# A change to a kernel

A Trainium2 kernel in Tile for eight cores. Each change is traced through the code before it is run; then its result is given, and at the end why.

## The inputs

From the reference program:

~~~python
D_MODEL = 1024
BATCH = 1
SEQ = 1024
DEPTH = 1
HEAD_DIM = 64
D_MIX = D_MODEL
SSM_GROUP = 16
SSM_WIDTH = D_MIX // 4
SSM_GROUPS = SSM_WIDTH // SSM_GROUP
SSM_STATE = 64
DSA_HEADS = (D_MIX - SSM_WIDTH) // (2 * HEAD_DIM)
FOX_HEADS = DSA_HEADS
DSA_WIDTH = DSA_HEADS * HEAD_DIM
FOX_WIDTH = FOX_HEADS * HEAD_DIM
DSA_PATTERNS = ((128, 1), (512, 4), (2048, 16))
DSA_BLOCK = 128
FOX_BLOCK = 128
D_FF = ((8 * D_MODEL // 3 + 255) // 256) * 256
IN_SIZES = (SSM_WIDTH, 3 * DSA_WIDTH, 3 * FOX_WIDTH, FOX_HEADS)
N_IN = sum(IN_SIZES)
RMS_EPS = 1e-6
kernel_name = 'hybrid_s5_dilated_fox_block'
_drawn_inputs = setup_float32
def setup_float32(seed: int = 0) -> dict:
    key = jax.random.key(0)
    ks = jax.random.split(key, 24)
    f32 = jnp.float32
    L, D, G, P, C = DEPTH, D_MODEL, SSM_GROUPS, SSM_STATE, SSM_GROUP
    def nrm(k, shape, scale):
        return jax.random.normal(k, shape, f32) * scale
    def gain(k, shape):
        return 1.0 + 0.02 * jax.random.normal(k, shape, f32)
    n_idx = jnp.arange(P, dtype=f32)
    return {
        'x': jax.random.normal(ks[0], (BATCH, SEQ, D), f32),
        'g_pre_mix': gain(ks[1], (L, D)),
        'w_in': nrm(ks[2], (L, D, N_IN), D ** -0.5),
        'b_f': 1.0 + 3.0 * jax.random.uniform(ks[3], (L, FOX_HEADS), f32),
        'ssm_log_dt': jax.random.uniform(ks[4], (L, G), f32, math.log(1e-3), math.log(1e-1)),
        'ssm_a_re': -0.5 + 0.01 * jax.random.normal(ks[5], (L, G, P), f32),
        'ssm_a_im': math.pi * n_idx + 0.01 * jax.random.normal(ks[6], (L, G, P), f32),
        'ssm_b_re': nrm(ks[7], (L, G, P, C), (2 * C) ** -0.5),
        'ssm_b_im': nrm(ks[8], (L, G, P, C), (2 * C) ** -0.5),
        'ssm_c_re': nrm(ks[9], (L, G, C, P), (2 * P) ** -0.5),
        'ssm_c_im': nrm(ks[10], (L, G, C, P), (2 * P) ** -0.5),
        'ssm_d': nrm(ks[11], (L, SSM_WIDTH), 1.0),
        'w_glu': nrm(ks[12], (L, SSM_WIDTH, SSM_WIDTH), SSM_WIDTH ** -0.5),
        'b_glu': nrm(ks[13], (L, SSM_WIDTH), 0.01),
        'g_mix': gain(ks[14], (L, D_MIX)),
        'w_out': nrm(ks[15], (L, D_MIX, D), D_MIX ** -0.5),
        'g_post_mix': gain(ks[16], (L, D)),
        'g_pre_ffn': gain(ks[17], (L, D)),
        'w_gate_up': nrm(ks[18], (L, D, 2 * D_FF), D ** -0.5),
        'w_down': nrm(ks[19], (L, D_FF, D), D_FF ** -0.5),
        'g_post_ffn': gain(ks[20], (L, D)),
    }
def setup_float32(seed=0):
    import zlib
    import numpy as np
    out = dict(_drawn_inputs(seed))
    spreads = {}
    factors = {'ssm_a_re': 8.0,
     'ssm_b_re': 3.358,
     'ssm_b_im': 3.402,
     'ssm_c_re': 3.332,
     'ssm_c_im': 3.374,
     'b_glu': 8.0,
     'g_mix': 3.541,
     'g_post_mix': 3.493,
     'g_pre_ffn': 3.466,
     'g_post_ffn': 5.126}
    for name, (base, spread) in spreads.items():
        noise = np.random.default_rng([zlib.crc32(name.encode()), seed]).standard_normal(out[name].shape)
        drawn = base * np.exp(spread * noise) if base else spread * noise
        out[name] = __import__('jax').numpy.asarray(drawn.astype(out[name].dtype))
    for name, factor in factors.items():
        out[name] = (out[name] * factor).astype(out[name].dtype)
    return out
def setup_inputs():
    return {k: jnp.asarray(v).astype(jnp.bfloat16) for k, v in setup_float32(0).items()}
~~~

## The kernel

This version passes the check below. Parts that the changes do not touch are left out, as marked.

~~~python
import math
import numpy as np
import concourse.bass as bass
import concourse.tile as tile
from concourse import mybir
from concourse.libnrt import PhysicalAddress, get_dma_mask_from_physical, logical_to_physical_core_id
ACT = mybir.ActivationFunctionType
ALU = mybir.AluOpType
AX = mybir.AxisListType
F32, BF16, F16 = mybir.dt.float32, mybir.dt.bfloat16, mybir.dt.float16
NEG = -60000.0
GROUPS = [list(range(8))]
def input_shard_spec():
    ax = ("core_a", "core_b", "hbm")
    return {
        "ssm_log_dt": (None, ax),
        "ssm_a_re": (None, ax, None),
        "ssm_a_im": (None, ax, None),
        "ssm_b_re": (None, ax, None, None),
        "ssm_b_im": (None, ax, None, None),
        "ssm_c_re": (None, ax, None, None),
        "ssm_c_im": (None, ax, None, None),
        "ssm_d": (None, ax),
    }
def _mask_value(kind, d):
    d = np.asarray(d)
    if kind == 1:
        return np.where(d >= 0, 0.0, NEG)
    c = ((d >= 0) & (d <= 128)).astype(np.float64)
    c += (d >= 0) & (d <= 512) & (d % 4 == 0)
    c += (d >= 0) & (d <= 2048) & (d % 16 == 0)
    return np.where(c > 0, np.log(np.maximum(c, 1)), NEG)
# ... lines 33 to 36 left out
        for par in range(2):
# ... lines 38 to 46 left out
def _core_scalars():
    t = np.zeros((8, 128, 16), np.float32)
    for c in range(8):
        par, pp = c % 2, (c // 2) % 2
        t[c, :, 0] = 0.125 * (par == 0)
        t[c, :, 1] = 0.125 * (par == 1)
        t[c, :, 2] = float(c // 4 == 1)
        t[c, :, 4 + c % 4] = 1.0
        t[c, :, 10 + 4 + pp] = 1.0
    return t
def _const_table():
    p = np.arange(128)[:, None]
    return np.concatenate([
        np.broadcast_to(np.arange(257)[None], (128, 257)),
        np.triu(np.ones((128, 128))),
        (p // 16 == 0), (p // 16 == 1)], 1).astype(np.float32)
def _peers(arm):
    rank = arm.logical % 8
    base = arm.logical - rank
    phys = [logical_to_physical_core_id(base + r, arm.node_id_4, trn_type="TRN2") for r in range(8)]
    assert phys[rank] == arm.pa.phys
    peers = []
    for q in phys:
        pa = PhysicalAddress.from_phys(q, node_id=arm.node_id_4)
        peers.append((pa, get_dma_mask_from_physical(arm.pa.phys, q)))
    return rank, peers
def _scatter_masks(peers):
    far = [e for e in range(16) if all(m >> e & 1 for _, m in peers)]
    near = [e for e in range(16) if e not in far]
    near_mask = sum(1 << e for e in near)
    out = []
    for _, m in peers:
        pool = near if m & near_mask == near_mask else far
        out.append(1 << pool.pop(0) | 1 << pool.pop(0))
    return out
def kernel(tc, ins, outs):
    nc = tc.nc
    V, S, G, PE, SY = nc.vector, nc.scalar, nc.gpsimd, nc.tensor, nc.sync
# ... lines 85 to 87 left out
    ident_d = nc.inline_tensor(np.eye(128, dtype=np.float16), name="ident_tab")
    const_d = nc.inline_tensor(_const_table(), name="const_tab")
# ... lines 90 to 92 left out
    with es:
        per = es.enter_context(tc.tile_pool(name="per", bufs=1))
        ps = es.enter_context(tc.tile_pool(name="ps", bufs=1, space=bass.MemoryType.PSUM))
        def psA(shape, dt=F32):
            return ps.tile(shape, dt, tag="a", bufs=4, name="psa")
        def psB(shape, dt=F32):
            return ps.tile(shape, dt, tag="b", bufs=2, name="psb")
        wg = per.tile([128, 8, 2816], BF16, name="wg")
        wu = per.tile([128, 8, 2816], BF16, name="wu")
        wo = per.tile([128, 8, 1024], BF16, name="wo")
        mask = per.tile([128, 3584], F16, name="mask")
        core = per.tile([128, 16], F32, name="core")
        ident16 = per.tile([128, 128], F16, name="ident16")
        ident = per.tile([128, 128], BF16, name="ident")
        gpo = per.tile([128, 1024], BF16, name="gpo")
        gpf = per.tile([128, 1024], BF16, name="gpf")
        gfo = per.tile([128, 1024], BF16, name="gfo")
        xo = per.tile([128, 1024], BF16, name="xo")
        xgp = per.tile([128, 1024], BF16, name="xgp")
        gm = per.tile([128, 8], BF16, name="gm")
        gmf = per.tile([128, 8], F32, name="gmf")
        wglu = per.tile([128, 2, 256], BF16, name="wglu")
        bglu = per.tile([128, 2], BF16, name="bglu")
        bgluf = per.tile([128, 2], F32, name="bgluf")
        eps = per.tile([128, 1], F32, name="eps")
        ones_b = per.tile([128, 1], BF16, name="ones_b")
        gR = per.tile([128, 2, 128], BF16, name="gR")
        yG = per.tile([128, 2, 128], BF16, name="yG")
        yA = per.tile([128, 4, 128], BF16, name="yA")
        yB = per.tile([128, 2, 128], BF16, name="yB")
        half = per.tile([128, 4], F32, name="half")
        hT = per.tile([128, 8, 1024], BF16, name="hT", tag="hw", bufs=1)
        T_ = mask[:, 0:1024]
# ... lines 126 to 128 left out
        sp = es.enter_context(tc.tile_pool(name="ssm", bufs=1))
        sc_c = tc.tile_pool(name="ssmc", bufs=1)
        sc = sc_c.__enter__()
        qkv_c = tc.tile_pool(name="qkv", bufs=1)
        qkv = qkv_c.__enter__()
        qa = qkv.tile([128, 1024], BF16, name="qa")
        ka = qkv.tile([128, 1024], BF16, name="ka")
        qb = qkv.tile([128, 512], BF16, name="qb")
        kb_ = qkv.tile([128, 1024], BF16, name="kb_")
        vab = qkv.tile([128, 8, 2, 65], BF16, name="vab")
        U = qkv.tile([128, 256], BF16, name="U")
        early = tc.tile_pool(name="early", bufs=1)
        ep = early.__enter__()
        W = ep.tile([128, 8, 418], BF16, name="W")
        wf6 = ep.tile([128, 8, 6], BF16, name="wf6")
        bf6 = ep.tile([128, 6], BF16, name="bf6")
        gpre = ep.tile([128, 8], BF16, name="gpre")
        ctab = sc.tile([128, 387], F32, name="ctab")
        ramp, tri, pm = ctab[:, 0:257], ctab[:, 257:385], ctab[:, 385:387]
        onesf = ep.tile([128, 128], F32, name="onesf")
        are = sc.tile([128, 1], BF16, name="are")
        aim = sc.tile([128, 1], BF16, name="aim")
        ldt = sc.tile([128, 1], BF16, name="ldt")
        bre = sc.tile([128, 16], BF16, name="bre")
        bim = sc.tile([128, 16], BF16, name="bim")
        cri = sc.tile([32, 2, 64], BF16, name="cri")
        cblk = sc.tile([32, 2, 128], BF16, name="cblk")
        dsk = sc.tile([128, 32], BF16, name="dsk")
        x2 = ins["x"][0]
        xv = x2.rearrange("(i p) d -> p i d", p=128)
        w_in = ins["w_in"][0].rearrange("(k p) n -> p k n", p=128)
        xp = [per.tile([128, 2, 1024], BF16, name="xp", tag="t4k", bufs=5) for _ in range(4)]
        x_t = [xp[i // 2][:, i % 2, :] for i in range(8)]
        def bc(ap, n=128):
            return ap.partition_broadcast(n).rearrange("p o f -> p (o f)")
        ms = tc.manual_schedule()
        ms.__enter__()
        def load_w(eng, j):
            eng.dma_start(W[:, :, j * 128:j * 128 + 64], w_in[:, :, bass.ds(qa0 + j * 384, 64)])
            eng.dma_start(W[:, :, j * 128 + 64:j * 128 + 128], w_in[:, :, bass.ds(qb0 + j * 384, 64)])
        SY.dma_start(xp[0][:, 0, :], xv[:, 0, :])
        for g in range(2):
            S.dma_start(ldt[g * 64:(g + 1) * 64, :], bc(ins["ssm_log_dt"][0:1, g:g + 1], 64))
        SY.dma_start(xp[0][:, 1, :], xv[:, 1, :])
        S.dma_start(aim[:], ins["ssm_a_im"][0].rearrange("g (p o) -> (g p) o", o=1))
        S.dma_start(ident16[:], ident_d[:, :])
        SY.dma_start(xp[1][:], xv[:, 2:4, :])
        S.dma_start(ctab[:], const_d[:, :])
# ... lines 177 to 182 left out
        G.dma_start(core[:], core_d[bass.ds(pidG, 1)].rearrange("o p f -> (o p) f"))
        G.dma_start(W[:, :, 386:418], w_in[:, :, bass.ds(pidG * 32, 32)])
        S.dma_start(gpre[:], ins["g_pre_mix"][0].rearrange("(k p) -> p k", p=128))
        S.dma_start(wf6[:], w_in[:, :, 2560:2566])
        G.dma_start(bf6[:], bc(ins["b_f"][0:1, :]))
        G.dma_start(are[:], ins["ssm_a_re"][0].rearrange("g (p o) -> (g p) o", o=1))
        SY.dma_start(xp[2][:], xv[:, 4:6, :])
        load_w(SY, 1)
        SY.dma_start(xp[3][:], xv[:, 6:8, :])
        load_w(SY, 0)
# ... lines 193 to 205 left out
        mi = SY.snap((pidS // 4) * 2 + pidS % 2)
# ... lines 207 to 215 left out
        wd_v = ins["w_down"][0].rearrange("(k p) n -> p k n", p=128)
        chunks = [(c * 512, 512) for c in range(5)] + [(2560, 256)]
        for ci, (c0, cw) in enumerate(chunks):
            SY.dma_start(wg[:, :, c0:c0 + cw], wgu_v[:, :, c0:c0 + cw])
            SY.dma_start(wu[:, :, c0:c0 + cw], wgu_v[:, :, 2816 + c0:2816 + c0 + cw])
        wd_t = {}
        ss = ep.tile([128, 8], F32, name="ss")
        lt = ep.tile([128, 8], F32, name="lt")
        rs = ep.tile([128, 8], F32, name="rs")
        fsb = ep.tile([128, 2, 8], F32, name="fsb")
        ur = ep.tile([128, 8, 32], BF16, name="ur")
        tq = ep.tile([128, 256], F32, name="tq")
        gpref = ep.tile([128, 8], F32, name="gpref")
        wsel = ep.tile([128, 8, 6], F32, name="wsel")
        wfs = ep.tile([128, 8, 2], F32, name="wfs")
        bsel = ep.tile([128, 6], F32, name="bsel")
        bfs = ep.tile([128, 2], F32, name="bfs")
        hh_, tp_, vp_ = {}, {}, {}
        def st(i):
            junk = ep.tile([128, 1024], BF16, name="junk", tag=f"junk{i % 2}", bufs=1)
            if i % 2:
                S.activation(junk[:], x_t[i], ACT.Square, accum_out=ss[:, i:i + 1])
            else:
                V.tensor_tensor_reduce(junk[:], x_t[i], x_t[i], 1.0, 0.0, ALU.mult, ALU.add, ss[:, i:i + 1])
        def rst(a):
            S.activation(lt[:, a:a + 2], ss[:, a:a + 2], ACT.Ln, bias=eps[:], scale=1.0 / 1024)
            S.activation(rs[:, a:a + 2], lt[:, a:a + 2], ACT.Exp, scale=-0.5)
            for i in (a, a + 1):
                hh_[i] = ep.tile([128, 1024], BF16, name="h", tag="h", bufs=4)
                V.tensor_scalar(hh_[i][:], x_t[i], rs[:, i:i + 1], None, ALU.mult)
        def tr(i):
            tp_[i] = psA([128, 8, 128], BF16)
            for k in range(8):
                PE.transpose(tp_[i][:, k, :], hh_[i][:, k * 128:(k + 1) * 128], ident[:])
        def ev(i):
            (V.tensor_copy if i % 2 else S.copy)(hT[:, :, i * 128:(i + 1) * 128], tp_[i][:])
        def vm(i):
            vp_[i] = psA([128, 162])
            for k in range(8):
                PE.matmul(vp_[i][:], hT[:, k, i * 128:(i + 1) * 128], W[:, k, 256:418], start=(k == 0), stop=(k == 7))
        def vv(i):
            vp = vp_[i]
            S.copy(vab[:, i, :, 0:64], vp[:, 0:128].rearrange("p (h c) -> p h c", h=2))
            V.tensor_tensor(fsb[:, :, i], vp[:, 128:130], bfs[:], ALU.add)
            V.tensor_copy(ur[:, i, :], vp[:, 130:162])
        def fsel():
            V.tensor_copy(gpref[:], gpre[:])
            for h in range(2):
                oh = core[:, 4 + 6 * h:10 + 6 * h]
                V.tensor_tensor(wsel[:], wf6[:], oh.unsqueeze(1).to_broadcast([128, 8, 6]), ALU.mult)
                V.tensor_reduce(wfs[:, :, h], wsel[:], AX.X, ALU.add)
                V.tensor_tensor(bsel[:], bf6[:], oh, ALU.mult)
                V.tensor_reduce(bfs[:, h:h + 1], bsel[:], AX.X, ALU.add)
            V.tensor_copy(W[:, :, 384:386], wfs[:])
        def fold(a, b):
            for k in range(8):
                V.tensor_scalar(W[:, k, a:b], W[:, k, a:b], gpref[:, k:k + 1], None, ALU.mult)
        kq_ = {}
        def qk_mm(hf, q):
            kq_[hf, q] = psB([128, 512])
            for k in range(8):
                PE.matmul(kq_[hf, q][:], W[:, k, 0:128] if q else W[:, k, 128:256], hT[:, k, hf * 512:hf * 512 + 512], start=(k == 0), stop=(k == 7))
        def k_ev(hf):
            c = slice(hf * 512, (hf + 1) * 512)
            S.copy(ka[0:64, c], kq_[hf, 0][0:64, :])
            S.copy(kb_[64:128, c], kq_[hf, 0][64:128, :])
        def q_ev(hf):
            c = slice(hf * 512, (hf + 1) * 512)
            V.tensor_scalar(qa[0:64, c], kq_[hf, 1][0:64, :], 0.125, None, ALU.mult)
            qv = kq_[hf, 1][64:128, :].rearrange("p (b two r) -> p b two r", two=2, r=64)
            tqv = tq[64:128, 0:256].rearrange("p (b r) -> p b r", r=64)
            V.tensor_scalar(tqv, qv[:, :, 0, :], core[64:128, 0:1], None, ALU.mult)
            V.scalar_tensor_tensor(qb[64:128, hf * 256:(hf + 1) * 256].rearrange("p (b r) -> p b r", r=64), qv[:, :, 1, :], core[64:128, 1:2], tqv, ALU.mult, ALU.add)
        TWO_PI = 2 * math.pi
        MAGIC = 12582912.0
        def stt(dst, in0, scalar, in1, op0, op1, r=slice(0, 128)):
            f = list(in0.shape[1:])
            n = int(np.prod(f))
            tm = sc.tile([128, n], F32, name="stt", tag=f"stt{n}", bufs=1)
            tv = tm[r, :] if len(f) == 1 else tm[r, :].rearrange("p (a b) -> p a b", b=f[-1])
            G.tensor_scalar(tv, in0, scalar, None, op0)
            G.tensor_tensor(dst, tv, in1, op1)
        def reduce_angle(dst, n):
            G.tensor_scalar(n, dst, 1.0 / TWO_PI, MAGIC, ALU.mult, ALU.add)
            G.tensor_scalar(n, n, MAGIC, -TWO_PI, ALU.subtract, ALU.mult)
            G.tensor_tensor(dst, n, dst, ALU.add)
            G.tensor_scalar(dst, dst, 3.1415925, -3.1415925, ALU.min, ALU.max)
        dt_ = sc.tile([128, 1], F32, name="dt_")
        lr = sc.tile([128, 1], F32, name="lr")
        th1 = sc.tile([128, 1], F32, name="th1")
        th4 = sc.tile([128, 1], F32, name="th4")
        nn = sc.tile([128, 5], F32, name="nn")
        sc5 = sc.tile([128, 2, 5], F32, name="sc5")
        dec = sc.tile([128, 5], F32, name="dec")
        pw = sc.tile([128, 2, 5], F32, name="pw")
        neg1 = sc.tile([128, 1], F32, name="neg1")
        hpi = sc.tile([128, 1], F32, name="hpi")
        rot = sp.tile([128, 2, 256], F32, name="rot")
        def ssm_angles():
            G.memset(hpi[:], math.pi / 2)
            G.memset(neg1[:], -1.0)
            S.activation(dt_[:], ldt[:], ACT.Exp)
            G.tensor_tensor(lr[:], are[:], dt_[:], ALU.mult)
            G.tensor_tensor(th1[:], aim[:], dt_[:], ALU.mult)
            reduce_angle(th1[:], nn[:, 0:1])
            G.tensor_scalar(sc5[:, 0, :], ramp[:, 0:5], th1[:], None, ALU.mult)
            reduce_angle(sc5[:, 0, :], nn[:])
            G.tensor_copy(th4[:], sc5[:, 0, 4:5])
            G.tensor_scalar(rot[:, 0, :], ramp[:, 0:256], th4[:], None, ALU.mult)
            reduce_angle(rot[:, 0, :], rot[:, 1, :])
            G.memset(qa[64:67, :], 1.0)
            G.memset(ka[96:97, :], 1.0)
            G.memset(qb[0:3, :], 1.0)
            G.memset(kb_[32:33, :], 1.0)
            G.memset(onesf[:], 1.0)
        def ssm_sines():
            for t in (sc5, rot):
                S.activation(t[:, 1, :], t[:, 0, :], ACT.Abs)
                S.activation(t[:, 0, :], t[:, 0, :], ACT.Sin)
                S.activation(t[:, 1, :], t[:, 1, :], ACT.Sin, scale=-1.0, bias=hpi[:])
        cf = sc.tile([128, 2], F32, name="cf")
        t1 = sc.tile([128, 4], F32, name="t1")
        am1 = sc.tile([128, 1], F32, name="am1")
        aref = sc.tile([128, 2], F32, name="aref")
        bbar = sc.tile([128, 2, 32], F32, name="bbar")
        bt = sc.tile([128, 16], F32, name="bt")
        ct = sc.tile([128, 2, 32], F32, name="ct")
        E = sc.tile([128, 2, 5, 32], F32, name="E")
        et = sc.tile([128, 5, 32], F32, name="et")
        Bj = sc.tile([128, 2, 4, 32], BF16, name="Bj")
        bj0 = sc.tile([128, 32], F32, name="bj0")
        bbb = sc.tile([128, 2, 32], BF16, name="bbb")
        dd = sc.tile([128, 32], F32, name="dd")
        Eb = sp.tile([128, 2, 5, 32], BF16, name="Eb")
        M2 = sp.tile([128, 2, 128], BF16, name="M2")
        M1 = sp.tile([128, 128], BF16, name="M1")
# ... lines 352 to 390 left out
        def ssm_m2():
            mps = psA([128, 2, 128], BF16)
            for i in range(2):
                PE.transpose(mps[:, i, :], Bj[:, i].rearrange("p j c -> p (j c)"), ident[:])
            V.tensor_copy(M2[:], mps[:])
        def ssm_e():
            def cb(i):
                return ct[:, i, :].unsqueeze(1).to_broadcast([128, 5, 32])
            def pb(i):
                return pw[:, i, :].unsqueeze(2).to_broadcast([128, 5, 32])
# ... lines 401 to 408 left out
        def ssm_m1():
            m1ps = psA([128, 128])
            for j in range(4):
                o = m1ps[32 * j:32 * j + 32, 32 * j:128]
                for i in range(2):
                    PE.matmul(o, bbb[:, i, :], Eb[:, i, 0:4 - j, :].rearrange("p d c -> p (d c)"), start=(i == 0), stop=(i == 1))
            for j in range(4):
                r = slice(32 * j, 32 * j + 32)
                V.tensor_tensor(M1[r, 32 * j:32 * j + 32], m1ps[r, 32 * j:32 * j + 32], dd[r, :], ALU.add)
                if j < 3:
                    V.tensor_copy(M1[r, 32 * j + 32:128], m1ps[r, 32 * j + 32:128])
        ssm_angles()
        st(0), st(1), rst(0)
        V.tensor_copy(ident[:], ident16[:])
        tr(0), tr(1)
        st(2), st(3), rst(2)
        ev(0), ev(1)
        S.activation(dec[:], ramp[:, 0:5], ACT.Exp, scale=lr[:])
        ssm_sines()
        S.preload_act_table_set("natural_log_exp_and_others")
        fsel(), fold(256, 418)
        tr(2), vm(0), tr(3), vm(1)
        st(4), st(5), rst(4)
        ev(2), vv(0), ev(3), vv(1)
        fold(0, 256)
        vm(2), vm(3), tr(4), tr(5)
        st(6), st(7), rst(6)
        qk_mm(0, 0), qk_mm(0, 1)
        vv(2), vv(3)
        ev(4), ev(5)
        tr(6), vm(4), tr(7), vm(5)
        k_ev(0), q_ev(0)
        ev(6), vv(4), ev(7), vv(5)
        vm(6), vm(7), vv(6), vv(7)
        fn = ep.tile([128, 2, 8], F32, name="fn")
        fe = ep.tile([128, 2, 8], F32, name="fe")
        lf = ep.tile([128, 2, 8], F32, name="lf")
        pre = ep.tile([128, 2, 8], F32, name="pre")
        c3 = ep.tile([128, 2, 8, 3], BF16, name="c3")
# ... lines 448 to 451 left out
        V.scalar_tensor_tensor(lf[:], fsb[:], 0.0, fe[:], ALU.min, ALU.subtract)
# ... lines 453 to 455 left out
        qk_mm(1, 0)
# ... lines 457 to 460 left out
        r1 = ep.tile([128, 2, 8], F32, name="r1")
# ... lines 462 to 470 left out
        for hf in range(2):
# ... lines 472 to 489 left out
        wh = per.tile([128, 8, 1024], BF16, name="wh", tag="hw", bufs=1)
# ... lines 491 to 497 left out
        att_c = tc.tile_pool(name="att", bufs=1)
        at = att_c.__enter__()
        aT = at.tile([64, 8, 128], BF16, name="aT")
        bT = at.tile([64, 8, 64], BF16, name="bT")
        gT = at.tile([32, 8, 128], BF16, name="gT")
        mx = at.tile([128, 12], F32, name="mx")
        nm = at.tile([128, 12], BF16, name="nm")
        def max_pass(q, k, blocks, mk, col):
            for n, (q0, nb, m0) in blocks:
                sp_ = psB([128, 1024])
                w = nb * 128
                for c in range(0, w, 512):
                    e = min(w, c + 512)
                    PE.matmul(sp_[:, c:e], q[:, q0:q0 + 128], k[:, c:e], start=True, stop=True)
                jk = at.tile([128, 1024], BF16, name="jk", tag="jk", bufs=1)
                V.tensor_tensor_reduce(jk[:, 0:w], sp_[:, 0:w], mk[:, m0:m0 + w], 1.0, -3.0e38, ALU.add, ALU.max, mx[:, col + n:col + n + 1])
        def max_a(*blks):
            max_pass(qa, ka, [(i, (i * 128, i + 1, 896 - i * 128)) for i in blks], T1, 0)
        def max_b(*blks):
            max_pass(qb, kb_, [(i, (i * 128, 2 * i + 2, 768 - i * 256)) for i in blks], X1, 8)
        def put_max(q, row, q0, col, n=4):
            V.tensor_scalar(nm[:, col:col + n], mx[:, col:col + n], -1.0, None, ALU.mult)
            mp = psA([128, 512])
            for i in range(n):
                PE.matmul(mp[row:row + 1, i * 128:(i + 1) * 128], nm[:, col + i:col + i + 1], ident[:], start=True, stop=True)
            S.copy(q[row:row + 1, q0:q0 + n * 128], mp[row:row + 1, 0:n * 128])
        def probs(k, kb, q, q0, w, mk):
            sps = psA([128, 512])
            PE.matmul(sps[:, 0:w], k[:, kb * 128:(kb + 1) * 128], q[:, q0:q0 + w], start=True, stop=False)
            PE.matmul(sps[:, 0:w], ident16[:], mk, start=False, stop=True)
            pt = at.tile([128, 512], BF16, name="pt", tag="pt", bufs=11)
            last = S.activation(pt[:, 0:w], sps[:, 0:w], ACT.Exp)
            return pt, q0, last
        def pv(h, pts, m, blk0):
            po = psA([128, 4, 65])
            for n in range(4):
                qblk = blk0 + n
                for kb in range(qblk + 1):
                    pt, q0, _ = pts[kb]
                    o = qblk * m - q0
                    PE.matmul(po[0:m, n, :], pt[:, o:o + m], vab[:, kb, h, :], start=(kb == 0), stop=(kb == qblk))
            rd = at.tile([128, 4], F32, name="rd", tag="rd", bufs=2)
            V.reciprocal(rd[0:m, :], po[0:m, :, 64])
            ya = at.tile([128, 4, 64], BF16, name="ya", tag="ya", bufs=2)
            V.tensor_tensor(ya[0:m], po[0:m, :, 0:64], rd[0:m, :].unsqueeze(2).to_broadcast([m, 4, 64]), ALU.mult)
            return ya
        def flip(ya, m, blk0, dst):
            tpa = psA([64, 4, m], BF16)
            for n in range(4):
                PE.transpose(tpa[:, n, :], ya[0:m, n, :], ident[0:m, 0:m])
            V.tensor_copy(dst[:, blk0:blk0 + 4, :], tpa[:])
        def prob_a(qh, kb):
            q0 = max(kb, 4 * qh) * 128
            w = (4 * qh + 4) * 128 - q0
            return probs(ka, kb, qa, q0, w, T_[:, q0 - kb * 128:q0 - kb * 128 + w])
        def prob_b(kb):
            w = 512 - kb * 64
            return probs(kb_, kb, qb, kb * 64, w, Th[:, 0:w])
# ... lines 556 to 564 left out
        zz = at.tile([128, 2, 256], F32, name="zz")
        z1 = at.tile([128, 2, 256], F32, name="z1")
        z2 = at.tile([128, 2, 256], F32, name="z2")
        hs = at.tile([128, 2, 257], BF16, name="hs")
# ... lines 569 to 594 left out
        for w in range(8):
            V.tensor_scalar(wo[:, w, :], wo[:, w, :], gmf[:, w:w + 1], None, ALU.mult)
        ssm_m1()
        pb += [prob_b(kb) for kb in range(5, 8)]
        yp = psB([128, 256])
# ... lines 600 to 603 left out
        ysb, g1 = z1[:, 0, :], z2[:, 0, :]
        S.copy(ysb, yp[:])
        G.tensor_tensor(g1, ysb, ysb, ALU.mult)
        G.tensor_scalar(g1, g1, 0.044715, 1.0, ALU.mult, ALU.add)
        G.tensor_tensor(g1, g1, ysb, ALU.mult)
        G.tensor_scalar(g1, g1, -50.0, None, ALU.max)
        S.activation(g1, g1, ACT.Exp, scale=-2.0 * math.sqrt(2.0 / math.pi))
        y3 = pv(1, pb, 64, 4)
        flip(y2, 64, 0, bT)
        V.tensor_scalar(g1, g1, 1.0, None, ALU.add)
        V.reciprocal(g1, g1)
        gTv = gT[:].rearrange("p b (c j) -> p (b c) j", j=4)
        for j in range(4):
            r = slice(32 * j, 32 * j + 32)
            V.tensor_tensor(gTv[:, :, j], ysb[r, :], g1[r, :], ALU.mult)
        flip(y3, 64, 4, bT)
        silu_i = S.preload_act_table_set("silu_and_others")
        ms.__exit__(None, None, None)
        with tc.collective(replica_groups=GROUPS, shared_outs=[gR[:], yA[:], yB[:]], sems=3) as cc:
            s0, s1, s2 = cc.sems
            for arm in tc.SwitchCoreId([mybir.EngineType.Pool], n=256):
                r, peers = _peers(arm)
                kd, pp, par = r // 4, (r // 2) % 2, r % 2
                masks = _scatter_masks(peers)
                def scatter(src, dst, sem):
                    cc.remote_dma_fused([
                        bass.RemoteDMATransfer(
                            dma_engine_mask=masks[d], srcs=[src[:, d, :]],
                            dsts=[bass.Dst(dst, rid=peers[d][0].rid, pnc=peers[d][0].pnc, write_sem=sem.sem)],
                            alu_op=bass.HOSTGEN_ALU_COPY)
                        for d in range(8)])
                scatter(gT, gR[(r % 4) * 32:(r % 4) * 32 + 32, r // 4, :], s0)
                scatter(aT, yA[par * 64:par * 64 + 64, 2 * kd + pp, :], s1)
                scatter(bT, yB[pp * 64:pp * 64 + 64, kd, par * 64:par * 64 + 64], s2)
            cc.wait_inc(s0, 16, acquire=[gR[:]])
            cc.wait_inc(s1, 16, acquire=[yA[:]])
            cc.wait_inc(s2, 16, acquire=[yB[:]])
        att_c.__exit__(None, None, None)
        qkv_c.__exit__(None, None, None)
        sc_c.__exit__(None, None, None)
        lp = es.enter_context(tc.tile_pool(name="late", bufs=1))
        ms = tc.manual_schedule()
        ms.__enter__()
        wl = lp.tile([128, 4, 1024], BF16, name="wl")
        V.tensor_copy(wh[0:1, 0, 0:1], yB[0:1, 0, 0:1])
        for k in (0, 4):
# ... lines 650 to 652 left out
        for k in range(8, 18, 2):
            wt = per.tile([128, 2, 1024], BF16, name="wt", tag="t4k", bufs=5)
            wd_t[k], wd_t[k + 1] = wt[:, 0, :], wt[:, 1, :]
            SY.dma_start(wt[:], wd_v[:, k:k + 2, :])
        SY.dma_start(wl[:], wd_v[:, 18:22, :])
        for k in range(18, 22):
            wd_t[k] = wl[:, k - 18, :]
        def rstd_pool(dst, mean_eps):
            G.tensor_tensor(dst, mean_eps, half[:, 0:mean_eps.shape[-1]], ALU.pow)
        def rstd2_pool(dst, parts, tmp):
            V.tensor_scalar(tmp, parts[:, 0:1], 1.0 / 1024, 1e-6, ALU.mult, ALU.add)
            V.scalar_tensor_tensor(tmp, parts[:, 1:2], 1.0 / 1024, tmp, ALU.mult, ALU.add)
            rstd_pool(dst, tmp)
        H = [slice(0, 512), slice(512, 1024)]
        jf = lp.tile([128, 1024], BF16, name="jf")
        sq = jf[:].rearrange("p (t r) -> p t r", t=8)
        r3 = lp.tile([128, 4], F32, name="r3")
        m3 = lp.tile([128, 4], F32, name="m3")
        sg = lp.tile([128, 2, 128], F32, name="sg")
        Y = lp.tile([128, 1024], F32, name="Y")
        Yb = lp.tile([128, 1024], BF16, name="Yb")
        Yg = lp.tile([128, 1024], F32, name="Yg")
        Ygg = lp.tile([128, 1024], BF16, name="Ygg")
        s1_ = lp.tile([128, 16], F32, name="s1_")
        diag = lp.tile([128, 128], BF16, name="diag")
        xT = lp.tile([128, 8, 128], BF16, name="xT")
        x1 = lp.tile([128, 1024], F32, name="x1")
# ... lines 680 to 685 left out
        def out_mm(o, n, c):
            for j, (y, _, w) in enumerate(br[n]):
                PE.matmul(o, y, wo[:, w, c], start=(j == 0), stop=(j == len(br[n]) - 1))
        def stats(st, n):
            for j, (_, q, _w) in enumerate(br[n]):
                PE.matmul(st[:, n:n + 1], sq[:, q, :], ones_b[:], start=(j == 0), stop=(j == len(br[n]) - 1))
# ... lines 692 to 702 left out
        st = psA([128, 4])
# ... lines 704 to 715 left out
        for hf in range(2):
            out_mm(yS[hf][:], 0, H[hf])
        for hf, c in enumerate(H):
            S.activation(Y[:, c], yD[:, c], ACT.Copy, scale=r3[:, 1:2])
        for hf, c in enumerate(H):
            V.scalar_tensor_tensor(Y[:, c], yF[hf][:], r3[:, 2:3], Y[:, c], ALU.mult, ALU.add)
            V.scalar_tensor_tensor(Yb[:, c], yS[hf][:], r3[:, 0:1], Y[:, c], ALU.mult, ALU.add)
# ... lines 723 to 725 left out
        tp = psB([128, 8, 128])
# ... lines 727 to 732 left out
        for k in range(8):
            ks = slice(k * 128, (k + 1) * 128)
            PE.matmul(tp[:, k, :], xgp[:, ks], ident[:], start=True, stop=False)
            PE.matmul(tp[:, k, :], Ygg[:, ks], diag[:], start=False, stop=True)
        S.copy(xT[:, 0:4, :], tp[:, 0:4, :])
        V.tensor_copy(xT[:, 4:8, :], tp[:, 4:8, :])
        for hf, c in enumerate(H):
# ... lines 740 to 742 left out
        aTt = lp.tile([128, 22, 128], BF16, name="aTt")
        dp = psB([128, 1024])
        acs = {}
        def gate_up(ci, w, name):
            cw = chunks[ci][1]
            o = psA([128, 512])
            for k in range(8):
                PE.matmul(o[:, 0:cw], xT[:, k, :], w[:, k, chunks[ci][0]:chunks[ci][0] + cw], start=(k == 0), stop=(k == 7))
            return o
        def turn(ci):
            nt = chunks[ci][1] // 128
            tq_ = psB([128, 4, 128], BF16)
            for n in range(nt):
                PE.transpose(tq_[:, n, :], acs[ci][:, n * 128:(n + 1) * 128], ident[:])
            V.tensor_copy(aTt[:, ci * 4:ci * 4 + nt, :], tq_[:, 0:nt, :])
        def down(ci, hfs):
            for hf in hfs:
                for k in range(ci * 4, ci * 4 + chunks[ci][1] // 128):
                    wk = wd_t[k]
                    PE.matmul(dp[:, H[hf]], aTt[:, k, :], wk[:, H[hf]], start=(k == 0), stop=(k == 21))
        for ci, (c0, cw) in enumerate(chunks):
# ... lines 764 to 769 left out
            ac = lp.tile([128, 512], BF16, name="ac", tag="ac", bufs=2)
# ... lines 771 to 780 left out
        fin = lp.tile([128, 2, 512], BF16, name="fin")
        for hf, c in enumerate(H):
# ... lines 783 to 785 left out
        for hf, c in enumerate(H):
# ... lines 787 to 806 left out
~~~

## The check

Each version is built for the chip and then run in the instruction-level simulator with its race detector on. The run must end, and the outputs must be finite and agree with the reference within bounds. A version can fail by a data race, a semaphore race, a deadlock, NaN or inf, wrong values, a read of memory that it has not written, or a refusal by the build. The simulator fills memory that was never written with NaN and refuses most reads of bytes that still belong to an earlier tile. Tile gives a tile its slot at its first write; tiles of one tag take their slots in the order in which the code first writes them, while other ready work may be reordered; a deadlock over slots is found when the kernel is built. The race detector takes semaphore waits and drains, with what follows from them, as order. Queue order serves between TensorE's matmuls and transposes, except in the row-tile case below; on another engine it does not order a compute instruction's write after an earlier compute instruction's read, whatever the distance. It also counts as data races, when nothing orders them, two engines on one PSUM bank and 32-partition quadrant, reads included; two matmuls from different row tiles of one tiling mode into one bank and quadrant; and two Pool instructions in which different Q7 cores both read or both write the same 16 partitions, the cores being counted from each operand's start partition. A wait on an engine's compute instruction covers its earlier compute instructions. Most reads of SBUF or PSUM bytes last written under another tensor's name are refused, padding included.

## Change 1, to the kernel above

~~~diff
--- before.py
+++ after.py
@@ -166,30 +166,32 @@
         def load_w(eng, j):
             eng.dma_start(W[:, :, j * 128:j * 128 + 64], w_in[:, :, bass.ds(qa0 + j * 384, 64)])
             eng.dma_start(W[:, :, j * 128 + 64:j * 128 + 128], w_in[:, :, bass.ds(qb0 + j * 384, 64)])
+        warm = ep.tile([128, 512], BF16, name="warm")
+        V.memset(warm[:], 0.0)
         SY.dma_start(xp[0][:, 0, :], xv[:, 0, :])
+        SY.dma_start(ident16[:], ident_d[:, :])
+        SY.dma_start(xp[0][:, 1, :], xv[:, 1, :])
         for g in range(2):
             S.dma_start(ldt[g * 64:(g + 1) * 64, :], bc(ins["ssm_log_dt"][0:1, g:g + 1], 64))
-        SY.dma_start(xp[0][:, 1, :], xv[:, 1, :])
         S.dma_start(aim[:], ins["ssm_a_im"][0].rearrange("g (p o) -> (g p) o", o=1))
-        S.dma_start(ident16[:], ident_d[:, :])
-        SY.dma_start(xp[1][:], xv[:, 2:4, :])
-        S.dma_start(ctab[:], const_d[:, :])
+        S.dma_start(are[:], ins["ssm_a_re"][0].rearrange("g (p o) -> (g p) o", o=1))
+        G.dma_start(ctab[:], const_d[:, :])
+        G.dma_start(gpre[:], ins["g_pre_mix"][0].rearrange("(k p) -> p k", p=128))
+        G.dma_start(wf6[:], w_in[:, :, 2560:2566])
+        G.dma_start(bf6[:], bc(ins["b_f"][0:1, :]))
         pid = nc.partition_id()
         pidS = SY.snap(SY.partition_id())
         pidG = G.snap(G.partition_id())
         qa0 = SY.snap((pidS // 4) * 1152 + 256 + (pidS % 4) * 64)
         qb0 = SY.snap((pidS // 4) * 1152 + 512 + ((pidS // 2) % 2) * 64)
         load_w(SY, 2)
+        SY.dma_start(xp[1][:], xv[:, 2:4, :])
         G.dma_start(core[:], core_d[bass.ds(pidG, 1)].rearrange("o p f -> (o p) f"))
         G.dma_start(W[:, :, 386:418], w_in[:, :, bass.ds(pidG * 32, 32)])
-        S.dma_start(gpre[:], ins["g_pre_mix"][0].rearrange("(k p) -> p k", p=128))
-        S.dma_start(wf6[:], w_in[:, :, 2560:2566])
-        G.dma_start(bf6[:], bc(ins["b_f"][0:1, :]))
-        G.dma_start(are[:], ins["ssm_a_re"][0].rearrange("g (p o) -> (g p) o", o=1))
+        load_w(SY, 1)
         SY.dma_start(xp[2][:], xv[:, 4:6, :])
-        load_w(SY, 1)
+        load_w(SY, 0)
         SY.dma_start(xp[3][:], xv[:, 6:8, :])
-        load_w(SY, 0)
         SY.dma_start(bre[:], ins["ssm_b_re"][0].rearrange("g p c -> (g p) c"))
         SY.dma_start(bim[:], ins["ssm_b_im"][0].rearrange("g p c -> (g p) c"))
         SY.dma_start(cri[:, 0, :], ins["ssm_c_re"][0].rearrange("g c p -> (g c) p"))
@@ -203,6 +205,11 @@
         V.memset(qb[0:64, :], 0.0)
         V.memset(kb_[0:64, :], 0.0)
         V.memset(vab[:, :, :, 64:65], 1.0)
+        V.memset(qa[64:67, :], 1.0)
+        V.memset(ka[96:97, :], 1.0)
+        V.memset(qb[0:3, :], 1.0)
+        V.memset(kb_[32:33, :], 1.0)
+        V.memset(onesf[:], 1.0)
         mi = SY.snap((pidS // 4) * 2 + pidS % 2)
         SY.dma_start(mask[:], mask_d[bass.ds(mi, 1)].rearrange("o p f -> (o p) f"))
         SY.dma_start(wo[:], ins["w_out"][0].rearrange("(t p) d -> p t d", p=128))
@@ -215,16 +222,19 @@
         wgu_v = ins["w_gate_up"][0].rearrange("(k p) n -> p k n", p=128)
         wd_v = ins["w_down"][0].rearrange("(k p) n -> p k n", p=128)
         chunks = [(c * 512, 512) for c in range(5)] + [(2560, 256)]
-        for ci, (c0, cw) in enumerate(chunks):
+        def load_gu(ci):
+            c0, cw = chunks[ci]
             SY.dma_start(wg[:, :, c0:c0 + cw], wgu_v[:, :, c0:c0 + cw])
             SY.dma_start(wu[:, :, c0:c0 + cw], wgu_v[:, :, 2816 + c0:2816 + c0 + cw])
+        load_gu(0), load_gu(1), load_gu(2)
         wd_t = {}
         ss = ep.tile([128, 8], F32, name="ss")
         lt = ep.tile([128, 8], F32, name="lt")
         rs = ep.tile([128, 8], F32, name="rs")
         fsb = ep.tile([128, 2, 8], F32, name="fsb")
         ur = ep.tile([128, 8, 32], BF16, name="ur")
-        tq = ep.tile([128, 256], F32, name="tq")
+        tq = ep.tile([128, 512], F32, name="tq")
+        tq2 = ep.tile([128, 256], F32, name="tq2")
         gpref = ep.tile([128, 8], F32, name="gpref")
         wsel = ep.tile([128, 8, 6], F32, name="wsel")
         wfs = ep.tile([128, 8, 2], F32, name="wfs")
@@ -233,31 +243,41 @@
         hh_, tp_, vp_ = {}, {}, {}
         def st(i):
             junk = ep.tile([128, 1024], BF16, name="junk", tag=f"junk{i % 2}", bufs=1)
-            if i % 2:
-                S.activation(junk[:], x_t[i], ACT.Square, accum_out=ss[:, i:i + 1])
-            else:
-                V.tensor_tensor_reduce(junk[:], x_t[i], x_t[i], 1.0, 0.0, ALU.mult, ALU.add, ss[:, i:i + 1])
-        def rst(a):
-            S.activation(lt[:, a:a + 2], ss[:, a:a + 2], ACT.Ln, bias=eps[:], scale=1.0 / 1024)
-            S.activation(rs[:, a:a + 2], lt[:, a:a + 2], ACT.Exp, scale=-0.5)
-            for i in (a, a + 1):
-                hh_[i] = ep.tile([128, 1024], BF16, name="h", tag="h", bufs=4)
-                V.tensor_scalar(hh_[i][:], x_t[i], rs[:, i:i + 1], None, ALU.mult)
+            S.activation(junk[:], x_t[i], ACT.Square, accum_out=ss[:, i:i + 1])
+        hl = ep.tile([128, 2, 2, 4], BF16, name="hl")
+        sel0 = ep.tile([8, 4], BF16, name="sel0")
+        sel = ep.tile([8, 4, 128], BF16, name="sel")
+        rsT = ep.tile([8, 2, 128], BF16, name="rsT")
+        rsB = ep.tile([128, 1024], F32, name="rsB")
+        def rst(hf):
+            a = slice(hf * 4, hf * 4 + 4)
+            S.activation(lt[:, a], ss[:, a], ACT.Ln, bias=eps[:], scale=1.0 / 1024)
+            S.activation(rs[:, a], lt[:, a], ACT.Exp, scale=-0.5)
+            V.tensor_copy(hl[:, hf, 0, :], rs[:, a])
+            V.tensor_tensor(hl[:, hf, 1, :], rs[:, a], hl[:, hf, 0, :], ALU.subtract)
+        def rsb(hf):
+            t = psA([8, 128], BF16)
+            PE.transpose(t[:], hl[:, hf].rearrange("p a b -> p (a b)"), ident[:])
+            V.tensor_copy(rsT[:, hf, :], t[:])
+            b = psA([128, 512])
+            for i in range(4):
+                PE.matmul(b[:, i * 128:(i + 1) * 128], sel[:, i, :], rsT[:, hf, :], start=True, stop=True)
+            S.copy(rsB[:, hf * 512:hf * 512 + 512], b[:])
         def tr(i):
             tp_[i] = psA([128, 8, 128], BF16)
             for k in range(8):
-                PE.transpose(tp_[i][:, k, :], hh_[i][:, k * 128:(k + 1) * 128], ident[:])
+                PE.transpose(tp_[i][:, k, :], x_t[i][:, k * 128:(k + 1) * 128], ident[:])
         def ev(i):
-            (V.tensor_copy if i % 2 else S.copy)(hT[:, :, i * 128:(i + 1) * 128], tp_[i][:])
+            (S.copy if i in (2, 4, 6) else V.tensor_copy)(hT[:, :, i * 128:(i + 1) * 128], tp_[i][:])
         def vm(i):
             vp_[i] = psA([128, 162])
             for k in range(8):
                 PE.matmul(vp_[i][:], hT[:, k, i * 128:(i + 1) * 128], W[:, k, 256:418], start=(k == 0), stop=(k == 7))
         def vv(i):
-            vp = vp_[i]
-            S.copy(vab[:, i, :, 0:64], vp[:, 0:128].rearrange("p (h c) -> p h c", h=2))
-            V.tensor_tensor(fsb[:, :, i], vp[:, 128:130], bfs[:], ALU.add)
-            V.tensor_copy(ur[:, i, :], vp[:, 130:162])
+            vp, r = vp_[i], rs[:, i:i + 1]
+            S.activation(vab[:, i, :, 0:64], vp[:, 0:128].rearrange("p (h c) -> p h c", h=2), ACT.Copy, scale=r)
+            S.activation(ur[:, i, :], vp[:, 130:162], ACT.Copy, scale=r)
+            V.scalar_tensor_tensor(fsb[:, :, i], vp[:, 128:130], r, bfs[:], ALU.mult, ALU.add)
         def fsel():
             V.tensor_copy(gpref[:], gpre[:])
             for h in range(2):
@@ -277,13 +297,14 @@
                 PE.matmul(kq_[hf, q][:], W[:, k, 0:128] if q else W[:, k, 128:256], hT[:, k, hf * 512:hf * 512 + 512], start=(k == 0), stop=(k == 7))
         def k_ev(hf):
             c = slice(hf * 512, (hf + 1) * 512)
-            S.copy(ka[0:64, c], kq_[hf, 0][0:64, :])
-            S.copy(kb_[64:128, c], kq_[hf, 0][64:128, :])
+            V.tensor_tensor(ka[0:64, c], kq_[hf, 0][0:64, :], rsB[0:64, c], ALU.mult)
+            V.tensor_tensor(kb_[64:128, c], kq_[hf, 0][64:128, :], rsB[64:128, c], ALU.mult)
         def q_ev(hf):
             c = slice(hf * 512, (hf + 1) * 512)
-            V.tensor_scalar(qa[0:64, c], kq_[hf, 1][0:64, :], 0.125, None, ALU.mult)
-            qv = kq_[hf, 1][64:128, :].rearrange("p (b two r) -> p b two r", two=2, r=64)
-            tqv = tq[64:128, 0:256].rearrange("p (b r) -> p b r", r=64)
+            V.scalar_tensor_tensor(qa[0:64, c], kq_[hf, 1][0:64, :], 0.125, rsB[0:64, c], ALU.mult, ALU.mult)
+            V.tensor_tensor(tq[64:128, :], kq_[hf, 1][64:128, :], rsB[64:128, c], ALU.mult)
+            qv = tq[64:128, :].rearrange("p (b two r) -> p b two r", two=2, r=64)
+            tqv = tq2[64:128, :].rearrange("p (b r) -> p b r", r=64)
             V.tensor_scalar(tqv, qv[:, :, 0, :], core[64:128, 0:1], None, ALU.mult)
             V.scalar_tensor_tensor(qb[64:128, hf * 256:(hf + 1) * 256].rearrange("p (b r) -> p b r", r=64), qv[:, :, 1, :], core[64:128, 1:2], tqv, ALU.mult, ALU.add)
         TWO_PI = 2 * math.pi
@@ -295,11 +316,11 @@
             tv = tm[r, :] if len(f) == 1 else tm[r, :].rearrange("p (a b) -> p a b", b=f[-1])
             G.tensor_scalar(tv, in0, scalar, None, op0)
             G.tensor_tensor(dst, tv, in1, op1)
-        def reduce_angle(dst, n):
-            G.tensor_scalar(n, dst, 1.0 / TWO_PI, MAGIC, ALU.mult, ALU.add)
-            G.tensor_scalar(n, n, MAGIC, -TWO_PI, ALU.subtract, ALU.mult)
-            G.tensor_tensor(dst, n, dst, ALU.add)
-            G.tensor_scalar(dst, dst, 3.1415925, -3.1415925, ALU.min, ALU.max)
+        def reduce_angle(E_, dst, n):
+            E_.tensor_scalar(n, dst, 1.0 / TWO_PI, MAGIC, ALU.mult, ALU.add)
+            E_.tensor_scalar(n, n, MAGIC, -TWO_PI, ALU.subtract, ALU.mult)
+            E_.tensor_tensor(dst, n, dst, ALU.add)
+            E_.tensor_scalar(dst, dst, 3.1415925, -3.1415925, ALU.min, ALU.max)
         dt_ = sc.tile([128, 1], F32, name="dt_")
         lr = sc.tile([128, 1], F32, name="lr")
         th1 = sc.tile([128, 1], F32, name="th1")
@@ -315,19 +336,19 @@
             G.memset(hpi[:], math.pi / 2)
             G.memset(neg1[:], -1.0)
             S.activation(dt_[:], ldt[:], ACT.Exp)
+            G.tensor_tensor(th1[:], aim[:], dt_[:], ALU.mult)
+            reduce_angle(G, th1[:], nn[:, 0:1])
+            G.tensor_scalar(sc5[:, 0, :], ramp[:, 0:5], th1[:], None, ALU.mult)
+            reduce_angle(G, sc5[:, 0, :], nn[:])
+            G.tensor_copy(th4[:], sc5[:, 0, 4:5])
             G.tensor_tensor(lr[:], are[:], dt_[:], ALU.mult)
-            G.tensor_tensor(th1[:], aim[:], dt_[:], ALU.mult)
-            reduce_angle(th1[:], nn[:, 0:1])
-            G.tensor_scalar(sc5[:, 0, :], ramp[:, 0:5], th1[:], None, ALU.mult)
-            reduce_angle(sc5[:, 0, :], nn[:])
-            G.tensor_copy(th4[:], sc5[:, 0, 4:5])
-            G.tensor_scalar(rot[:, 0, :], ramp[:, 0:256], th4[:], None, ALU.mult)
-            reduce_angle(rot[:, 0, :], rot[:, 1, :])
-            G.memset(qa[64:67, :], 1.0)
-            G.memset(ka[96:97, :], 1.0)
-            G.memset(qb[0:3, :], 1.0)
-            G.memset(kb_[32:33, :], 1.0)
-            G.memset(onesf[:], 1.0)
+        def ssm_rot():
+            V.tensor_scalar(rot[:, 0, :], ramp[:, 0:256], th4[:], None, ALU.mult)
+            reduce_angle(V, rot[:, 0, :], rot[:, 1, :])
+        def dummy(n):
+            o = psB([128, 512])
+            for _ in range(n):
+                PE.matmul(o[:], warm[:, 0:128], warm[:], start=True, stop=True)
         def ssm_sines():
             for t in (sc5, rot):
                 S.activation(t[:, 1, :], t[:, 0, :], ACT.Abs)
@@ -418,28 +439,41 @@
                 if j < 3:
                     V.tensor_copy(M1[r, 32 * j + 32:128], m1ps[r, 32 * j + 32:128])
         ssm_angles()
-        st(0), st(1), rst(0)
+        dummy(8)
         V.tensor_copy(ident[:], ident16[:])
-        tr(0), tr(1)
-        st(2), st(3), rst(2)
-        ev(0), ev(1)
+        V.tensor_tensor(sel0[:], ident[0:8, 0:4], ident[0:8, 4:8], ALU.add)
+        V.tensor_copy(sel[:], sel0[:].unsqueeze(2).to_broadcast([8, 4, 128]))
+        tr(0), ev(0), st(0)
+        tr(1), ev(1), st(1)
+        fsel(), fold(256, 418)
+        tr(2), tr(3), vm(0), vm(1)
+        ev(2), st(2), ev(3), st(3)
+        rst(0)
+        ssm_rot()
+        vv(0), vv(1)
+        vm(2), vm(3)
+        fold(128, 256)
+        vv(2), vv(3)
+        tr(4), tr(5)
         S.activation(dec[:], ramp[:, 0:5], ACT.Exp, scale=lr[:])
+        ev(4), ev(5)
         ssm_sines()
         S.preload_act_table_set("natural_log_exp_and_others")
-        fsel(), fold(256, 418)
-        tr(2), vm(0), tr(3), vm(1)
-        st(4), st(5), rst(4)
-        ev(2), vv(0), ev(3), vv(1)
-        fold(0, 256)
-        vm(2), vm(3), tr(4), tr(5)
-        st(6), st(7), rst(6)
-        qk_mm(0, 0), qk_mm(0, 1)
-        vv(2), vv(3)
-        ev(4), ev(5)
-        tr(6), vm(4), tr(7), vm(5)
-        k_ev(0), q_ev(0)
-        ev(6), vv(4), ev(7), vv(5)
-        vm(6), vm(7), vv(6), vv(7)
+        rsb(0)
+        qk_mm(0, 0)
+        fold(0, 128)
+        k_ev(0)
+        qk_mm(0, 1)
+        st(4), st(5)
+        tr(6), tr(7), ev(6), ev(7)
+        vm(4), vm(5)
+        q_ev(0)
+        st(6), st(7), rst(1)
+        vm(6), vm(7)
+        qk_mm(1, 0)
+        vv(4), vv(5)
+        rsb(1)
+        vv(6), vv(7)
         fn = ep.tile([128, 2, 8], F32, name="fn")
         fe = ep.tile([128, 2, 8], F32, name="fe")
         lf = ep.tile([128, 2, 8], F32, name="lf")
@@ -449,11 +483,11 @@
         V.scalar_tensor_tensor(fn[:], fsb[:], -1.0, fsb[:], ALU.mult, ALU.min)
         S.activation(fe[:], fn[:], ACT.Exp)
         S.activation(fe[:], fe[:], ACT.Ln, bias=1.0)
+        S.preload_act_table_set("exp_and_others")
         V.scalar_tensor_tensor(lf[:], fsb[:], 0.0, fe[:], ALU.min, ALU.subtract)
         V.tensor_scalar(lf[:], lf[:], core[:, 2:3], -1.0, ALU.mult, ALU.mult)
         for hh in range(2):
             V.tensor_tensor_scan(pre[:, hh, 1:8], onesf[:, 0:7], lf[:, hh, 0:7], 0.0, ALU.mult, ALU.add)
-        qk_mm(1, 0)
         k_ev(1)
         cps2 = psA([128, 16])
         PE.matmul(cps2[:], tri, lf[:].rearrange("p h i -> p (h i)"), start=True, stop=False)
@@ -592,8 +626,6 @@
         y1 = pv(0, p1, 128, 4)
         pb += [prob_b(kb) for kb in range(2, 5)]
         flip(y1, 128, 4, aT)
-        for w in range(8):
-            V.tensor_scalar(wo[:, w, :], wo[:, w, :], gmf[:, w:w + 1], None, ALU.mult)
         ssm_m1()
         pb += [prob_b(kb) for kb in range(5, 8)]
         yp = psB([128, 256])
@@ -601,22 +633,21 @@
         for i in range(2):
             PE.matmul(yp[:], Eb[:, i, 1:5, :].rearrange("p d c -> p (d c)"), hs[:, i, 0:256], start=False, stop=(i == 1))
         y2 = pv(1, pb, 64, 0)
-        ysb, g1 = z1[:, 0, :], z2[:, 0, :]
+        ysb, g1, g2 = z1[:, 0, :], z2[:, 0, :], z1[:, 1, :]
         S.copy(ysb, yp[:])
-        G.tensor_tensor(g1, ysb, ysb, ALU.mult)
-        G.tensor_scalar(g1, g1, 0.044715, 1.0, ALU.mult, ALU.add)
-        G.tensor_tensor(g1, g1, ysb, ALU.mult)
-        G.tensor_scalar(g1, g1, -50.0, None, ALU.max)
-        S.activation(g1, g1, ACT.Exp, scale=-2.0 * math.sqrt(2.0 / math.pi))
+        S.activation(g1, yp[:], ACT.Square, scale=math.sqrt(0.044715))
+        S.activation(g2, yp[:], ACT.Copy, scale=0.5)
+        V.scalar_tensor_tensor(g1, g1, 1.0, ysb, ALU.add, ALU.mult)
+        S.activation(g1, g1, ACT.Tanh, scale=math.sqrt(2.0 / math.pi))
         y3 = pv(1, pb, 64, 4)
         flip(y2, 64, 0, bT)
-        V.tensor_scalar(g1, g1, 1.0, None, ALU.add)
-        V.reciprocal(g1, g1)
         gTv = gT[:].rearrange("p b (c j) -> p (b c) j", j=4)
         for j in range(4):
             r = slice(32 * j, 32 * j + 32)
-            V.tensor_tensor(gTv[:, :, j], ysb[r, :], g1[r, :], ALU.mult)
+            V.scalar_tensor_tensor(gTv[:, :, j], g1[r, :], 1.0, g2[r, :], ALU.add, ALU.mult)
         flip(y3, 64, 4, bT)
+        for w in (2, 3, 4, 5, 6, 7, 0, 1):
+            V.tensor_scalar(wo[:, w, :], wo[:, w, :], gmf[:, w:w + 1], None, ALU.mult)
         silu_i = S.preload_act_table_set("silu_and_others")
         ms.__exit__(None, None, None)
         with tc.collective(replica_groups=GROUPS, shared_outs=[gR[:], yA[:], yB[:]], sems=3) as cc:
@@ -632,8 +663,8 @@
                             dsts=[bass.Dst(dst, rid=peers[d][0].rid, pnc=peers[d][0].pnc, write_sem=sem.sem)],
                             alu_op=bass.HOSTGEN_ALU_COPY)
                         for d in range(8)])
+                scatter(aT, yA[par * 64:par * 64 + 64, 2 * kd + pp, :], s1)
                 scatter(gT, gR[(r % 4) * 32:(r % 4) * 32 + 32, r // 4, :], s0)
-                scatter(aT, yA[par * 64:par * 64 + 64, 2 * kd + pp, :], s1)
                 scatter(bT, yB[pp * 64:pp * 64 + 64, kd, par * 64:par * 64 + 64], s2)
             cc.wait_inc(s0, 16, acquire=[gR[:]])
             cc.wait_inc(s1, 16, acquire=[yA[:]])
@@ -646,14 +677,20 @@
         ms.__enter__()
         wl = lp.tile([128, 4, 1024], BF16, name="wl")
         V.tensor_copy(wh[0:1, 0, 0:1], yB[0:1, 0, 0:1])
+        def load_wt(k):
+            wt = per.tile([128, 2, 1024], BF16, name="wt", tag="t4k", bufs=5)
+            wd_t[k], wd_t[k + 1] = wt[:, 0, :], wt[:, 1, :]
+            SY.dma_start(wt[:], wd_v[:, k:k + 2, :])
         for k in (0, 4):
             SY.dma_start(wh[:, k:k + 4, :], wd_v[:, k:k + 4, :])
         for k in range(8):
             wd_t[k] = wh[:, k, :]
-        for k in range(8, 18, 2):
-            wt = per.tile([128, 2, 1024], BF16, name="wt", tag="t4k", bufs=5)
-            wd_t[k], wd_t[k + 1] = wt[:, 0, :], wt[:, 1, :]
-            SY.dma_start(wt[:], wd_v[:, k:k + 2, :])
+        load_gu(3)
+        load_wt(8), load_wt(10)
+        load_gu(4)
+        load_wt(12), load_wt(14)
+        load_gu(5)
+        load_wt(16)
         SY.dma_start(wl[:], wd_v[:, 18:22, :])
         for k in range(18, 22):
             wd_t[k] = wl[:, k - 18, :]
@@ -719,11 +756,14 @@
             S.activation(Y[:, c], yD[:, c], ACT.Copy, scale=r3[:, 1:2])
         for hf, c in enumerate(H):
             V.scalar_tensor_tensor(Y[:, c], yF[hf][:], r3[:, 2:3], Y[:, c], ALU.mult, ALU.add)
+        for hf, c in enumerate(H):
             V.scalar_tensor_tensor(Yb[:, c], yS[hf][:], r3[:, 0:1], Y[:, c], ALU.mult, ALU.add)
             S.activation(jf[:, c], Yb[:, c], ACT.Square, accum_out=s1_[:, hf:hf + 1])
         for c in H:
             V.tensor_tensor(Ygg[:, c], Yb[:, c], gpg[:, c], ALU.mult)
-        tp = psB([128, 8, 128])
+        tps = [psB([128, 4, 128]) for _ in range(2)]
+        for k in range(8):
+            PE.matmul(tps[k // 4][:, k % 4, :], xgp[:, k * 128:(k + 1) * 128], ident[:], start=(k % 4 == 0), stop=False)
         V.tensor_scalar(s1_[:, 2:3], s1_[:, 0:1], 1.0 / 1024, 1e-6, ALU.mult, ALU.add)
         V.scalar_tensor_tensor(s1_[:, 2:3], s1_[:, 1:2], 1.0 / 1024, s1_[:, 2:3], ALU.mult, ALU.add)
         rstd_pool(r1, s1_[:, 2:3])
@@ -732,10 +772,9 @@
         V.tensor_scalar(diag[:], ident[:], r1, None, ALU.mult)
         for k in range(8):
             ks = slice(k * 128, (k + 1) * 128)
-            PE.matmul(tp[:, k, :], xgp[:, ks], ident[:], start=True, stop=False)
-            PE.matmul(tp[:, k, :], Ygg[:, ks], diag[:], start=False, stop=True)
-        S.copy(xT[:, 0:4, :], tp[:, 0:4, :])
-        V.tensor_copy(xT[:, 4:8, :], tp[:, 4:8, :])
+            PE.matmul(tps[k // 4][:, k % 4, :], Ygg[:, ks], diag[:], start=False, stop=(k % 4 == 3))
+        S.copy(xT[:, 0:4, :], tps[0][:])
+        V.tensor_copy(xT[:, 4:8, :], tps[1][:])
         for hf, c in enumerate(H):
             V.scalar_tensor_tensor(x1[:, c], Yg[:, c], r1, xo[:, c], ALU.mult, ALU.add)
             S.activation(jf[:, c], x1[:, c], ACT.Square, accum_out=s1_[:, 4 + hf:5 + hf])
~~~

### Trace

1. The diff, hunk by hunk.
- Loads: new `warm` (ep, 1 KiB); DMAs of `ident16`, `are`, `ctab`, `gpre`, `wf6`, `bf6` and `xp` change queue or place.
- Memsets of `qa`, `ka`, `qb`, `kb_`, `onesf` go from Pool to Vector.
- `load_gu` splits the wg/wu loads; chunks 3 to 5 move after the collective.
- `st`, `rst`, `tr`, `ev`, `vv`: raw x is transposed, and the rms factor is applied after the matmuls. New `hl`, `sel0`, `sel`, `rsT`, `rsB`, `tq2`; tag "h" goes.
- `rsb`: two "a" tiles per call. `dummy`: one "b" tile.
- `reduce_angle` takes an engine; `rot` moves to Vector.
- The main order is rewritten; `qk_mm(1, 0)` comes earlier; a preload of `exp_and_others` is added.
- GELU is written with Tanh; the `wo` scaling moves later; the aT scatter goes before gT.
- `tp` becomes two "b" tiles `tps`, with the x half issued early.

2. Loads. Does a DMA use a value not yet made? `load_w(SY, 2)` stays below `qa0 = SY.snap(...)`, and the `core` load stays below `pidG`. All three `load_w` calls remain: j=2 fills 256:384, j=1 fills 128:256, j=0 fills 0:128. None of the moved DMAs transposes or casts, so each issuing queue is allowed.

3. Memsets. Could a zero fill overwrite the ones? They stand after `V.memset(qb[0:64, :], 0.0)` and its companions on Vector, and Tile tracks the write after write. Starts are 64, 96, 0, 32, 0. `onesf` is written before its scan.

4. SBUF. Early pool: added `warm` 1024, `tq` +1024, `tq2` 1024, `sel` 1024, `rsT` 512, `rsB` 4096, `hl` 32, `sel0` 32, total 8768; removed "h" 4 × 2048 = 8192. Growth is 576 bytes. The printed tiles before it come to about 165 KB (per), 3.5 (ssm), 6.7 (ssmc), 9.8 (qkv) and 22 (early), near 207 KB in decimal against about 212,800 bytes. The exact total cannot be formed because tiles may lie in omitted lines. A growth of 576 overflows only if those leave less than that, and nothing printed shows it.

5. Mathematics of the late scale. hT now holds x exactly in BF16, and W rows are scaled by `gpref`. `fold(256, 418)` follows `fsel`, which wrote 384:386. `vv` multiplies by `rs[:, i:i+1]` and adds `bfs` afterwards, equal to the former sum. For q and k the token is on the free axis, so `rsB` is needed.

6. Is `rsB` right? `hl[:, hf]` viewed as [128, 8] has hi in columns 0..3 and lo in 4..7; the transpose puts them on rows 0..7. `sel0[r, i]` is 1 for r=i and r=i+4. With lhsT `sel[:, i, :]` the output at [m, n] is hi[i, n] + lo[i, n]: token i*128+n on every partition m. First trip i=0 writes 0:128, i=2 writes 256:384, i=3 writes 384:512. Each has start=True in one bank, but nothing accumulates and columns are disjoint, so cleared bits lose nothing. All use the same 8 rows.

7. "a" slots (4), in first-write order: tr0=1, tr1=2, tr2=3, tr3=4, vm0=5 (needs ev0), vm1=6 (ev1), vm2=7 (ev2), vm3=8 (ev3), tr4=9 (vv0), tr5=10 (vv1), rsb(0) t=11 (vv2), b=12 (vv3), tr6=13 (ev4), tr7=14 (ev5), vm4=15 (copy to `rsT`), vm5=16 (copy to `rsB`), vm6=17 (ev6), vm7=18 (ev7), rsb(1) t=19 (vv4), b=20 (vv5), `cps2`=21 (vv6). Every release is issued earlier in code than the write that needs it, and the work before each release depends only on earlier code. There is no cycle.

8. "b" slots (2): dummy=1, qk00=2, qk01=3 (dummy, same PE queue), qk10=4 (`k_ev(0)`, issued before). The omitted lines presumably hold the fourth product; its slot is freed by `q_ev(0)`, already issued. `warm` is written before dummy reads it.

9. Data readiness. `rst(0)` follows st 0..3 and precedes vv0; `rst(1)` follows st 6,7 and precedes vv4. `rsb(0)` precedes `k_ev(0)`; `rsb(1)` precedes `k_ev(1)`. `fold(128, 256)` precedes qk00, and `fold(0, 128)` precedes qk01. `ident` and `sel` are built before any use.

10. Operands. `k_ev` reads one PSUM tensor and `rsB`; the Trainium skill's Vector/PSUM pages let one tensor input come from PSUM. In `q_ev` the SBUF pairs `qv`/`tqv` both start at partition 64. `tq` 512 = 4·2·64 and `tq2` 256 = 4·64. In the gT loop g1 and g2 start in the same quadrant. No differing-quadrant pair arises.

11. rot on Vector. `th4` comes from Pool and `ramp` from DMA, both tracked. The MAGIC rounding needs fp32 steps, and the skill gives Vector fp32 compute. `ssm_sines` follows `ssm_rot` and the write of `dec`; `lr` is made on Pool before `dec`.

12. GELU. Square(√0.044715·y)+1 times y, tanh with √(2/π), then (tanh+1)·0.5y: the tanh form, identical to the former y/(1+exp(−2u)). `g2 = z1[:, 1, :]` reuses scan scratch; prior accesses are tracked under the same tile. The skill lists tanh in `exp_and_others`, with exp.

13. Tail loads. wg and wu share no slot. Chunks 3 to 5 are loaded before the code of `gate_up`. The wt tiles still come in order 8, 10, 12, 14, 16 over five slots whose xp holders were read long before. Moving the `wo` scaling keeps it before `out_mm`. The scatters use separate semaphores, each still waited on to 16, so their order is free.

14. `tps`: could the split groups lose sums? Each tile is 2 KiB in a 4 KiB slot, so one bank each. k=0 clears the bank with start; k=1..3 find clear bits and overwrite; then Ygg adds onto set bits in all four column blocks. k=4 starts the other bank. No second start hits either bank. The slots need `yD` freed; its Scalar reads into Y stand earlier. `dp` then needs the copy of `tps[0]`, and the first `turn` that of `tps[1]`, both issued before. S and V copy from different banks.

15. Forecast: no certain fault was found. The riskiest new access is the second pass adding into `tps` without start; `start=(k % 4 == 0)` closes it, setting the bits once per bank. Some doubt remains over the small SBUF growth and omitted lines. The version is expected to pass.

Verdict before the run: it passes the check (chance of passing: 82 in 100).

### Result

The version passed the check.

## Why change 1 passed

A near version deadlocked:

~~~text
concourse.bass_interp.DeadlockException: Deadlock detected!
Tile psa_581 (needed by I-582, InstMatmult from kernel.py::261) is waiting for a slot of tag 'a' of pool 'ps' (bufs=4); all of that tag's slots are held by psa_524, psa_533, psa_554, psa_563.
If the tiles on a line above must be live at the same time, raise bufs= for their tag or give some of them another tag.
Core 0, ins I-583, InstTensorCopy from kernel.py::262 deadlocked waiting for instruction I-582, InstMatmult from kernel.py::261 to complete in instruction I-583
Core 0, ins I-585, InstMatmult from kernel.py::265 deadlocked waiting for instruction I-583, InstTensorCopy from kernel.py::262 to complete in instruction I-585
[cut]
~~~

From that version to this one (the hunks that bear on the fault; 2 others are left out):

~~~diff
--- before.py
+++ after.py
@@ -473,6 +472,7 @@
         vm(6), vm(7)
         qk_mm(1, 0)
+        vv(4), vv(5)
         rsb(1)
-        vv(4), vv(5), vv(6), vv(7)
+        vv(6), vv(7)
         fn = ep.tile([128, 2, 8], F32, name="fn")
         fe = ep.tile([128, 2, 8], F32, name="fe")
@@ -764,5 +764,5 @@
         tps = [psB([128, 4, 128]) for _ in range(2)]
         for k in range(8):
-            PE.matmul(tps[k // 4][:, k % 4, :], xgp[:, k * 128:(k + 1) * 128], ident[:], start=True, stop=False)
+            PE.matmul(tps[k // 4][:, k % 4, :], xgp[:, k * 128:(k + 1) * 128], ident[:], start=(k % 4 == 0), stop=False)
         V.tensor_scalar(s1_[:, 2:3], s1_[:, 0:1], 1.0 / 1024, 1e-6, ALU.mult, ALU.add)
         V.scalar_tensor_tensor(s1_[:, 2:3], s1_[:, 1:2], 1.0 / 1024, s1_[:, 2:3], ALU.mult, ALU.add)
~~~

The easiest place to break was tag "a", with four slots. `rsb` takes two of them, `t` and `b`. Before `rsb(1)` the last four "a" tiles are the outputs of `vm(4)` to `vm(7)`, and only `vv` reads them. In the passing order `vv(4), vv(5)` stand before `rsb(1)`, so their slots go to `t` and `b`.

The near version called `rsb(1)` before all four `vv`. Its message says that `psa_581` waits for a slot of tag 'a' held by four tiles. Their numbers fit the `vm(4)` to `vm(7)` outputs: 524 and 533, and 554 and 563, are nine apart, one tile and eight matmuls. After 563 come eight matmuls, then the nine numbers of `qk_mm(1, 0)`, then `t` of `rsb(1)` as 581, so I-582 is its transpose. I-583, the copy into `rsT`, waits for I-582, and I-585, the first `sel` matmul, waits for I-583. `vv(4)` stands later in code on Scalar and Vector, behind the work of `rsb(1)`, so no slot comes free.

A second risk was also repaired. With `start=True` on every `xgp` matmul, a later start clears the bank's bits (PSUM page). `start=(k % 4 == 0)` clears each bank once.

On a chip. No chip run of this version is shown, and a pass in the simulator leaves that open.

The trace in hindsight. The forecast was right. Step 7 decided it: t=19 needs vv4, b=20 needs vv5, and both are issued earlier. Step 14 rightly closed the bank bits.

Step 13, "five slots whose xp holders were read long before": only four `xp` tiles are printed (`range(4)`); the fifth slot has no printed `xp` holder.

Step 14, "`dp` then needs the copy of `tps[0]`, and the first `turn` that of `tps[1]`": a slot is given at first write, and in the printed code `dp` is first written by `down(0, ...)`, which reads the `aTt` that `turn(0)` makes. The first `turn` therefore comes before `dp`. Both copies are issued earlier, so the conclusion stands.

Step 15, "setting the bits once per bank": start clears the bits once per bank; each of the four matmuls sets those of its own columns.

Step 4's total, step 8's fourth product and step 14's claim that `yD` held a "b" slot rest on left-out lines or a guess; the Scalar reads of `yD` are printed. The pass settles that the space fits and that the build finds no slot cycle.

To carry over. When a helper that takes several slots of a shared PSUM tag is moved in a hand-ordered kernel, number that tag's tiles by first write and check that the readers freeing the needed slots are issued before it. When accumulating matmuls in one bank are regrouped, check that no later start falls between a block's first and second matmul.
